# A change to a kernel

A Trainium2 kernel in Tile. Each change is traced through the code before it is run; then its result is given, and at the end why.

## The inputs

From the reference program:

~~~python
D_MODEL = 1024
BATCH = 1
SEQ = 1024
DEPTH = 1
MEM_LEN = 256
CHUNK = 128
SG_GROUPS = 8
SG_GROUP_DIM = 64
SG_WIDTH = SG_GROUPS * SG_GROUP_DIM
MLA_HEADS = 8
MLA_NOPE = 64
MLA_ROPE = 32
MLA_V = 64
MLA_QK = MLA_NOPE + MLA_ROPE
MLA_Q_RANK = 384
MLA_KV_RANK = 256
MLA_WIDTH = MLA_HEADS * MLA_V
MEM_HEADS = 4
MEM_HEAD_DIM = 128
MEM_WIDTH = MEM_HEADS * MEM_HEAD_DIM
N_BRANCH = 3
D_FF = 2816
ROPE_BASE = 10000.0
EPS = 1e-6
Q_BLOCK = 128
NEG = -1e30
COL_U = 0
COL_V = COL_U + SG_WIDTH
COL_CQ = COL_V + SG_WIDTH
COL_CKV = COL_CQ + MLA_Q_RANK
COL_KR = COL_CKV + MLA_KV_RANK
COL_QM = COL_KR + MLA_ROPE
COL_GATE = COL_QM + MEM_WIDTH
IN_COLS = COL_GATE + N_BRANCH * D_MODEL
kernel_name = "hybrid_gated_sgu_mla_memxattn_macaron"
_drawn_inputs = setup_inputs
def setup_inputs(seed: int = 0) -> dict:
    key = jax.random.key(seed)
    ks = iter(jax.random.split(key, 40))
    def nrm(shape, scale):
        return jax.random.normal(next(ks), shape, jnp.float32) * scale
    def gain(n):
        return 1.0 + nrm((DEPTH, n), 0.05)
    L = DEPTH
    d = D_MODEL
    x = nrm((BATCH, SEQ, d), 1.0)
    mem = nrm((BATCH, MEM_LEN, d), 1.0)
    offset = jax.random.randint(next(ks), (BATCH, 1), 0, 1024, dtype=jnp.int32)
    positions = offset + jnp.arange(SEQ, dtype=jnp.int32)[None, :]
    return {
        "x": x,
        "mem": mem,
        "positions": positions,
        "ffn1_norm": gain(d),
        "ffn1_w_gu": nrm((L, d, 2 * D_FF), d ** -0.5),
        "ffn1_w_down": nrm((L, D_FF, d), D_FF ** -0.5),
        "mix_norm": gain(d),
        "w_in": nrm((L, d, IN_COLS), d ** -0.5),
        "b_gate": nrm((L, N_BRANCH * d), 0.02),
        "sg_ln_g": gain(SG_WIDTH),
        "sg_ln_b": nrm((L, SG_WIDTH), 0.02),
        "sg_w": nrm((L, SG_GROUPS, CHUNK, CHUNK), 0.5 * CHUNK ** -0.5),
        "sg_b": 1.0 + nrm((L, SG_GROUPS, CHUNK), 0.1),
        "mla_cq_norm": gain(MLA_Q_RANK),
        "mla_w_uq": nrm((L, MLA_Q_RANK, MLA_HEADS * MLA_QK), MLA_Q_RANK ** -0.5),
        "mla_ckv_norm": gain(MLA_KV_RANK),
        "mla_w_ukv": nrm((L, MLA_KV_RANK, MLA_HEADS * (MLA_NOPE + MLA_V)), MLA_KV_RANK ** -0.5),
        "mla_q_norm": gain(MLA_QK),
        "mla_k_norm": gain(MLA_QK),
        "mem_norm": gain(d),
        "mem_w_kv": nrm((L, d, 2 * MEM_WIDTH), d ** -0.5),
        "mem_q_norm": gain(MEM_HEAD_DIM),
        "mem_k_norm": gain(MEM_HEAD_DIM),
        "w_branch_a": nrm((L, SG_WIDTH, d), SG_WIDTH ** -0.5),
        "w_branch_b": nrm((L, MLA_WIDTH, d), MLA_WIDTH ** -0.5),
        "w_branch_c": nrm((L, MEM_WIDTH, d), MEM_WIDTH ** -0.5),
        "w_out": nrm((L, d, d), d ** -0.5),
        "ffn2_norm": gain(d),
        "ffn2_w_gu": nrm((L, d, 2 * D_FF), d ** -0.5),
        "ffn2_w_down": nrm((L, D_FF, d), D_FF ** -0.5),
    }
def setup_inputs(seed=0):
    import zlib
    import numpy as np
    out = dict(_drawn_inputs(seed))
    spreads = {}
    factors = {'ffn1_norm': 2.752,
     'b_gate': 8.0,
     'sg_ln_g': 53.845,
     'sg_ln_b': 200.0,
     'mla_cq_norm': 8.0,
     'mla_ckv_norm': 8.0,
     'mla_q_norm': 8.0,
     'mla_k_norm': 8.0,
     'mem_norm': 8.0,
     'mem_q_norm': 8.0,
     'mem_k_norm': 8.0,
     'ffn2_norm': 3.354,
     'sg_b': 8.0}
    for name, (base, spread) in spreads.items():
        noise = np.random.default_rng([zlib.crc32(name.encode()), seed]).standard_normal(out[name].shape)
        drawn = base * np.exp(spread * noise) if base else spread * noise
        out[name] = __import__('jax').numpy.asarray(drawn.astype(out[name].dtype))
    for name, factor in factors.items():
        out[name] = (out[name] * factor).astype(out[name].dtype)
    return out
~~~

## The kernel

This version passes the check below. Parts that the changes do not touch are left out, as marked.

~~~python
from contextlib import ExitStack, nullcontext
import concourse.bass as bass
import concourse.tile as tile
from concourse import mybir
from concourse._compat import with_exitstack
from concourse.masks import make_identity
F32 = mybir.dt.float32
F32R = mybir.dt.float32r
BF16 = mybir.dt.bfloat16
I32 = mybir.dt.int32
ACT = mybir.ActivationFunctionType
ALU = mybir.AluOpType
AXX = mybir.AxisListType.X
P = 128
D = 1024
S = 1024
DT = D // P
NT = S // P
F = 2816
FT = F // P
SGW = 512
# ... lines 22 to 25 left out
QK = NOPE + ROPE
VD = 64
QR = 384
KVR = 256
MH = 4
MD = 128
ML = 256
EPS = 1e-6
# ... lines 34 to 40 stand in the diff
        self.tc, self.nc, self.a, self.out, self.last = tc, tc.nc, a, out, None
        pool = lambda name, bufs=1, **k: ctx.enter_context(tc.tile_pool(name=name, bufs=bufs, **k))
        self.const = pool("const")
        self.small = pool("small", 4)
        self.hp = pool("hp", 16)
        self.xp = pool("xp", 10)
        self.wp = pool("wp")
        self.tp = pool("tp")
        self.ps = pool("ps", 1, space=bass.MemoryType.PSUM)
        self.dram = pool("dram", 1, space=bass.MemoryType.DRAM)
    def h4(self, dt=F32):
        return self.hp.tile([P, 2, 512], dt, name="h4", tag="h", bufs=16)
    def hrows(self):
        t = [[self.h4(F32R) for _ in range(2)] for _ in range(DT // 2)]
        return [tuple(x[:, d % 2] for x in t[d // 2]) for d in range(DT)]
    def x4(self, dt=F32):
        return self.xp.tile([P, 2, 512], dt, name="x4", tag="x", bufs=10)
    def split_pair(self, room=None):
        return tuple((room or self.x4)(F32R).rearrange("p a w -> p (a w)") for _ in range(2))
    def raw(self):
        return self.wp.tile([P, D], F32, name="raw", tag="raw", bufs=3)
    def wide(self, tag):
        return self.wp.tile([P, D], F32R, name=tag, tag=tag, bufs=5)
    def row(self):
        return self.tp.tile([P, 512], F32, name="t", tag="t", bufs=6)
    def fetch(self, src, rooms=()):
        n, width = src.shape[1:]
        per, rooms = D // width, list(rooms)
        for k0 in range(0, n, per):
            m = min(per, n - k0)
            raw = rooms.pop(0)().rearrange("p a w -> p (a w)") if rooms else self.raw()
            raw = raw[:, :m * width]
            self.nc.sync.dma_start(raw, src[:, k0:k0 + m, :].rearrange("p k w -> p (k w)"))
            yield m, width, raw
    def load(self, src, tiles=None, **kw):
        return self.convert(self.fetch(src), tiles, **kw)
    def convert(self, fetched, tiles=None, pool=()):
        out, at = [], 0
        for m, width, raw in fetched:
            hi, lo = tiles() if tiles else (self.wide("whi"), self.wide("wlo"))
# ... lines 81 to 86 left out
    def mm(self):
        return self.pm.tile([P, 2, 512], F32, name="mm", tag="mm", bufs=2)
# ... lines 89 to 92 left out
    def bank(self):
        return self.ps.tile([P, 512], F32, name="bank", tag="b", bufs=4)
    def split(self, hi, lo, src, eng=None):
        self.nc.scalar.copy(hi, src)
        return (eng or self.nc.vector).tensor_tensor(lo, src, hi.bitcast(F32), op=ALU.subtract)
# ... lines 98 to 100 left out
    def split_gain(self, hi, lo, src, g):
        self.nc.scalar.activation(hi, src, ACT.Copy, scale=g)
        self.nc.vector.scalar_tensor_tensor(
            lo, in0=src, scalar=g, in1=hi.bitcast(F32), op0=ALU.mult, op1=ALU.subtract
# ... lines 105 to 109 left out
        self.last = mmul(out, s[1], m[0], start=False, stop=last, **kw)
# ... lines 111 to 144 left out
    def stat(self, nm, n):
        return self.small.tile([P, n], F32, name=nm, tag=nm)
# ... lines 147 to 150 left out
    def constants(self):
        nc, const = self.nc, self.const
        self.ident = const.tile([P, P], F32, name="ident")
# ... lines 154 to 156 left out
        warm = const.tile([P, 1], F32, name="warm")
# ... lines 158 to 160 left out
        for _ in range(9):
# ... lines 162 to 174 left out
    def late_constants(self):
        nc, a, const = self.nc, self.a, self.const
        def load(name, shape):
            t = const.tile(shape, F32, name="c_" + name)
            nc.sync.dma_start(t, a[name])
            return t
        self.b_gate = load("b_gate", [P, 3 * DT])
        self.g_mix, self.g_ffn2, self.g_mem = (load(n + "_norm", [P, DT]) for n in ("mix", "ffn2", "mem"))
        self.g_cq = load("mla_cq_norm", [P, QR // P])
        self.sg_b = load("sg_b", [P, SGG])
# ... lines 185 to 207 left out
    def rope_tables(self, rope_g, pos_i, inv):
# ... lines 209 to 241 left out
        for key, unit in (("h", 2**22), ("m", 2**11), ("i", 1)):
            c = Fraction(unit) / (2 * pi)
            c -= round(c)
            hi = Fraction(round(c * 2**12), 2**12)
# ... lines 246 to 301 left out
    def token_sums(self, acc, late=False, bank=None):
# ... lines 303 to 311 left out
    def norm_scale(self, r, late=False, bank=None):
        n = r.shape[-1]
        b = (bank or self.bank)()
        for t in range(n):
            i = self.nc.tensor.transpose(
                b[:, t * P:(t + 1) * P], r[:, t:t + 1].to_broadcast([P, P]), self.ident)
            if late and t == 0:
                self.after(i, self.last)
        self.final = i
        return b[:, :n * P]
# ... lines 322 to 326 left out
    def norm_put(self, hi, lo, x, g, scale):
        self.nc.vector.scalar_tensor_tensor(x, in0=x, scalar=g, in1=scale, op0=ALU.mult, op1=ALU.mult)
        self.split(hi, lo, x)
# ... lines 330 to 333 left out
    def to_feature(self, dst, srcs, gain=None):
        nc = self.nc
        b = self.bank()
        m = srcs[0].shape[-1]
        for k, s in enumerate(srcs):
            nc.tensor.transpose(b[:m, k * P:(k + 1) * P], s, self.ident)
        v = b[:m, :len(srcs) * P]
        if gain is None:
            self.split(dst[0], dst[1], v)
        else:
            self.split_gain(dst[0], dst[1], v, gain)
    def latent(self, h):
# ... lines 346 to 352 left out
        def c_q(hf):
            acc, cols = None, slice(hf * 512, hf * 512 + 512)
# ... lines 355 to 363 left out
        with tc.tile_pool(name="lat", bufs=1) as p:
            wkv = self.load(
# ... lines 366 to 396 left out
    def qkv(self, cq, ckv, krr, krs, eps):
# ... lines 398 to 401 left out
        T = 2
# ... lines 403 to 456 left out
    def branches(self, br, yt, sink):
        nc, a, w = self.nc, self.a, {}
        steps = [(dt, hf) for hf in range(2) for dt in range(3)]
        steps += [(dt, hf) for dt in range(3, DT) for hf in range(2)]
        def weights(d):
            if d not in w:
                x = self.load(a["w_branch"][br, d // 2])
                w[d // 2 * 2], w[d // 2 * 2 + 1] = x[:4], x[4:]
        weights(0)
        yield
        for n, (dt, hf) in enumerate(steps):
            for d, _ in steps[n:n + 2]:
                weights(d)
            sig = self.row()
            nc.sync.dma_start(sig, self.sig[br * DT + dt][:, hf])
            b = self.bank()
            self.branch(b, w[dt], yt, hf)
            sink(dt, hf, sig, b)
            yield
    def branch_pairs(self, br, yt, more, room, steps, sink):
        nc, a, w, t = self.nc, self.a, {}, {}
        for dt, hf in steps:
            if dt not in w:
                x = self.load(a["w_branch"][br, dt // 2])
                w[dt], w[dt + 1] = x[:4], x[4:]
            if dt not in t:
                t[dt] = [x() for x in ((self.x4, room) if room else (self.x4,) if dt % 2 == 0 else ())]
                for x, src in zip(t[dt], (self.sig[br * DT + dt], more[dt])):
                    nc.sync.dma_start(x, src)
            x = [x[:, hf] for x in t[dt]]
            for src in (self.sig[br * DT + dt], more[dt])[len(x):]:
                x.append(self.row())
                nc.sync.dma_start(x[-1], src[:, hf])
            sig, m = x
            b = self.bank()
            self.branch(b, w[dt], yt, hf)
            nc.vector.tensor_tensor(sig, sig, b, op=ALU.mult)
            nc.gpsimd.tensor_tensor(sig, sig, m, op=ALU.add)
            sink(dt, hf, t[dt][0] if room else sig)
    def branch(self, ps, wb, yt, hf):
        for j in range(4):
            self.mm3(ps, wb[j], tuple(x[:, hf * 512:hf * 512 + 512] for x in yt[j]), j == 0, j == 3)
    def gelu_rows(self, dst, h, w, pairs):
        gelu = lambda d, x: self.nc.scalar.activation(d, x, ACT.Gelu)
        ps = [self.mm() for _ in range(2)] if pairs else [self.bank() for _ in range(4)]
        for d in range(DT):
            for i in range(4):
# ... lines 504 to 510 stand in the diff
        if True:
            ln_g = self.bcast_row(p, "ln_g", a["sg_ln_g"], SGW)
            ln_b = self.bcast_row(p, "ln_b", a["sg_ln_b"], SGW)
            ws = self.raw().rearrange("p (g t) -> p g t", g=SGG)
            nc.sync.dma_start(ws, a["sg_w"])
            nc.gpsimd.affine_select(
                out=ws, in_=ws, compare_op=ALU.is_ge, fill=0.0, base=0,
                pattern=[[0, SGG], [1, P]], channel_multiplier=-1,
            )
# ... lines 520 to 535 stand in the diff
                    r = self.rms(mv[:, :, 1], 2, 1)
                    for k in range(2):
                        nc.vector.scalar_tensor_tensor(
                            v[:, k], in0=v[:, k], scalar=mv[:, k, 0:1], in1=ln_g, op0=ALU.subtract, op1=ALU.mult)
# ... lines 540 to 572 stand in the diff
    def head_norm(self, x, ps):
        nc = self.nc
        nh = 2 * MH
        ss = self.stat("hn_ss", nh)
        for k in range(2):
            sq = self.row()
            nc.scalar.activation(sq, ps[k], ACT.Square)
            nc.scalar.copy(x[:, k].rearrange("p h d -> p (h d)"), ps[k])
            nc.vector.tensor_reduce(
                ss[:, k * MH:(k + 1) * MH], sq.rearrange("p (h d) -> p h d", d=MD), axis=AXX, op=ALU.add)
# ... lines 583 to 585 left out
    def squares(self, srcs):
        nc = self.nc
        ts = [self.wide(n).bitcast(F32) for n in ("whi", "wlo")]
        for t, src in zip(ts, srcs):
            for rows, x in src:
                nc.sync.dma_start(t[rows].rearrange("p (a w) -> p a w", a=x.shape[1]), x)
        yield
        for t in ts:
# ... lines 594 to 599 stand in the diff
        v, row = self.nc.vector, self.row()
        v.tensor_tensor(row, t[:, :512], t[:, 512:], op=ALU.add)
        v.tensor_tensor(row[:, :ML], row[:, :ML], row[:, ML:], op=ALU.add)
        self.m_r = self.const.tile([P, ML // P], F32, name="m_r")
        v.tensor_copy(self.m_r, self.rms(self.token_sums(row[:, :ML]), ML // P, D))
    def query_squares(self, z, pair):
        half = lambda o: slice(o * P // 2, (o + 1) * P // 2)
        return self.squares([[(half(o), z[ZQ + 2 * pair + o][half(n)]) for o in range(2)] for n in range(2)])
    def query_roots(self, pair, t):
        nc = self.nc
        b = self.bank()[:, :NT * 2]
        for n in range(NT):
            nc.tensor.matmul(b[:, 2 * n:2 * n + 2], t[:, n * P:(n + 1) * P], self.pick, start=True, stop=True)
        if pair == 0:
            self.mq_r, self.mq_nr = (
                self.const.tile([P, NT * MH], F32, name=n).rearrange("p (t h) -> p t h", h=MH) for n in ("mq_r", "mq_nr"))
        c = slice(2 * pair, 2 * pair + 2)
        nc.vector.tensor_copy(self.mq_r[:, :, c], self.rms(b, NT * 2, MD).rearrange("p (t h) -> p t h", h=2))
        nc.gpsimd.tensor_scalar(self.mq_nr[:, :, c], self.mq_r[:, :, c], -1.0, None, op0=ALU.mult)
# ... lines 619 to 634 stand in the diff
        def product(w):
            ps = self.mm()
            for d in range(DT):
                for i in range(2):
# ... lines 639 to 647 stand in the diff
        for hh in range(0, MH, 2):
            self.to_feature(
                tuple(t[:, hh:hh + 2].rearrange("p h m -> p (h m)") for t in kt),
                [x[:, t, hh + k] for k in range(2) for t in range(2)], self.mk_g,
            )
        self.split(vv[0], vv[1], ps)
        return kt, vv
    def mem_queries(self, pair, rooms):
        out = []
        for o in range(2):
            qs = next(rooms)
            for t, src in zip(qs, self.mq[2 * pair + o]):
                self.nc.sync.dma_start(t.bitcast(F32), src)
            out.append(qs)
        return out
    def mem_attention(self, qt, rooms, kt, vv, filler):
# ... lines 664 to 666 left out
        def scores(i, k):
            t = 2 * i + k
            sc = self.mm().rearrange("p a (b m) -> p (a b) m", b=2)
            for hh in range(MH):
                self.mm3(
                    sc[:, hh], tuple(x[:, t * P:(t + 1) * P] for x in qt[hh]), tuple(x[:, hh] for x in kt),
                    True, True)
            mx = self.stat("m_mx", MH)
            nc.vector.tensor_reduce(mx, sc, axis=AXX, op=ALU.min)
            nc.vector.tensor_tensor(mx, mx, r[:, t], op=ALU.mult)
            pr = rooms[t % len(rooms)]
            sm = self.stat("m_sm", MH)
            for hh in range(MH):
                nc.scalar.activation(
                    pr[:, hh], sc[:, hh], ACT.Exp, bias=mx[:, hh:hh + 1], scale=nr[:, t, hh:hh + 1],
                    accum_out=sm[:, hh:hh + 1])
            rs = self.stat("m_rs", MH)
            nc.vector.reciprocal(rs, sm)
            nc.gpsimd.tensor_tensor(pr, pr, rs.unsqueeze(2).to_broadcast([P, MH, ML]), op=ALU.mult)
            st[i, k] = pr
        def turn(i, k):
            if k == 0:
                st[i] = [tuple(self.wide(n).rearrange("p (h q) -> p h q", h=MH) for n in ("whi", "wlo")) for _ in range(2)]
            pr = st.pop((i, k))
            for m in range(2):
                self.to_feature4(
                    tuple(t[:, :, k * P:(k + 1) * P] for t in st[i][m]),
                    [pr[:, hh, m * P:(m + 1) * P] for hh in range(MH)])
        def value(i):
            pt = st.pop(i)
            for pair in range(MH // 2):
                o = self.bank().rearrange("p (b q) -> p b q", b=2)
                for hh in (2 * pair, 2 * pair + 1):
                    for m in range(2):
                        s = tuple(t[:, m, hh * MD:(hh + 1) * MD] for t in vv)
                        self.mm3(o[:, hh % 2], s, tuple(t[:, hh] for t in pt[m]), m == 0, m == 1)
                for hh in (2 * pair, 2 * pair + 1):
                    self.split(*(t[:, 2 * i * P:2 * (i + 1) * P] for t in yt[hh]), o[:, hh % 2])
        S, T, V = scores, turn, value
# ... lines 706 to 714 stand in the diff
        return yt
    def to_feature4(self, dst, srcs):
        b = self.bank().rearrange("p (c t) -> p c t", c=4)
        for k, s in enumerate(srcs):
            self.nc.tensor.transpose(b[:, k], s, self.ident)
        self.split(dst[0], dst[1], b)
    def attention(self):
        nc, tc = self.nc, self.tc
        scale = QK ** -0.5
        vv = [self.h4(F32R).rearrange("p a (x s d) -> p (a x) s d", s=2, d=VD) for _ in range(NT)]
        for i in range(0, NT, 2):
            raw = self.raw().rearrange("p (t d) -> p t d", t=2)
            nc.sync.dma_start(raw, self.vd[:, i:i + 2])
            for t in range(2):
                v = vv[i + t]
                for o in range(2):
                    src = raw[:, t].rearrange("p (x o d) -> p x o d", o=2, d=VD)[:, :, o]
                    d = v.rearrange("p (x o) s d -> p x o s d", o=2)[:, :, o]
                    self.split(d[:, :, o], d[:, :, 1 - o], src)
        yt, st, qkt, pair, ysum, inv = [], {}, {}, {}, {}, {}
        with tc.tile_pool(name="att", bufs=1) as p:
            self.causal_mask(p)
            gq = self.stat("a_gq", 1)
            nc.gpsimd.tensor_scalar(gq[:QK], self.g_ev["q"], -scale, None, op0=ALU.mult)
            gain = {"q": gq[:QK], "k": self.g_ev["k"]}
            def prepare(h):
                if h % 2 == 0:
# ... lines 742 to 744 left out
                    yt.append(self.split_pair())
                qkt[h] = [tuple(x[:QK] for x in self.split_pair(self.h4)) for _ in range(2)]
                for i in range(0, NT, 4):
                    for n, dst in (("k", qkt[h][1]), ("q", qkt[h][0])):
                        yield
                        self.to_feature(
                            tuple(x[:, i * P:(i + 4) * P] for x in dst),
# ... lines 752 to 781 left out
            def turn(h, j):
                prs, out = st[h, j], []
                for c in range(j + 1):
                    if c % 2 == 0:
                        hi, lo = (self.wide(n).rearrange("p (c q) -> p c q", c=2) for n in ("whi", "wlo"))
                    b = self.bank()
                    order = (2 * c + 1, 2 * c)
                    for s, kk in enumerate(order):
                        for t in range(2):
                            if kk <= 2 * j + t:
                                at = (2 * s + t) * P
                                nc.tensor.transpose(b[:, at:at + P], prs[t][:, kk * P:(kk + 1) * P], self.ident)
                    dst = hi[:, c % 2], lo[:, c % 2]
# ... lines 795 to 801 left out
            def value(h, j):
# ... lines 803 to 816 left out
                if h % 2 and j % 2:
# ... lines 818 to 830 left out
                    cols = slice((j - 1) * 2 * P, (j + 1) * 2 * P)
# ... lines 832 to 849 left out
    def mixer(self, norm):
# ... lines 851 to 856 left out
        pairs = lambda n: [tuple(x[:, i] for x in norm.op[n][p]) for p in range(2) for i in range(2)]
# ... lines 858 to 870 left out
        first = [(d, f) for f in range(2) for d in range(4)]
# ... lines 872 to 877 left out
    def project(self, merged, norm, sink):
        nc, a = self.nc, self.a
        tasks = []
        for half in range(2):
            for c in range(DT):
                w = self.load(a["w_out"][c])
                b = self.bank()
                for k in range(DT):
                    self.mm3(b, w[k], merged[half][k], k == 0, k == DT - 1)
# ... lines 887 to 889 left out
                sink(half, c)
                if tasks:
                    tasks.pop(0)()
            tasks = norm.first() if half == 0 else tasks
        for t in tasks:
            t()
    def store(self, rows, half, c):
        cols = slice(half * 512, half * 512 + 512)
        n = 1 if half == 1 and c >= DT - 2 else 2
        if n == 1 or c % 2:
            self.nc.sync.dma_start(
                self.out[c - n + 1:c + 1, :, cols].rearrange("c p t -> p c t"),
                rows.t[half, c // 2][:, c % 2 - n + 1:c % 2 + 1])
    def run(self):
        nc, tc, a = self.nc, self.tc, self.a
        x1d, x2d = (self.dram.tile([2, DT // 2, P, 2, 512], F32, name=n) for n in ("x1d", "x2d"))
        def from_input(rows, half, p):
            cols = slice(half * 512, half * 512 + 512)
            nc.sync.dma_start(
                rows.take(half, p), a["x"][2 * p:2 * p + 2, :, cols].rearrange("c p t -> p c t"))
        def keep(dst, rows, half, c):
            if c % 2:
                nc.sync.dma_start(dst[half, c // 2], rows.t[half, c // 2])
        with tc.tile_pool(name="f1", bufs=1) as fp, self.banks("f1ps") as self.pm:
            self.constants()
            g_ffn1 = self.const.tile([P, DT], F32, name="g_ffn1")
            norm = OpNorm(self, Rows(self), lambda: g_ffn1, True)
            ffn = SwiGLU(self, a["ffn1_w_gu"], a["ffn1_w_down"], fp, norm, 1)
# ... lines 918 to 924 stand in the diff
            norm = OpNorm(self, rows, lambda: self.g_mix)
            gates = Gates(self, a["w_gate"], fp, norm)
            r0 = self.const.tile([P, 4], F32, name="r0")
            def sink(half, c):
                add = norm.square(half, c)
                keep(x1d, rows, half, c)
# ... lines 931 to 934 left out
            def turn():
                norm.turn(0)
                scale = self.row()
                nc.scalar.copy(scale, norm.s[0])
                norm.s[0] = scale
            do = lambda f, *x: lambda: f(*x)
            E = mybir.EngineType
            with tc.manual_schedule(engines={E.PE, E.SP, E.DVE, E.Activation}):
                ffn.down(
                    rows, lambda half, p: from_input(rows, half, p), sink,
                    {(5, 2): [do(norm.tokens, 0), root], (5, 3): [turn]},
                    {(1, 0): [do(gates.first, 0)], (1, 4): [do(gates.sums, 0)],
                     (5, 3): [do(norm.high, 0), do(norm.low, 0)], (5, 4): [do(norm.apart, 0), do(gates.first, 1)],
                     (5, 5): [do(norm.high, 1)], (6, 0): [do(norm.low, 1)], (6, 1): [do(norm.apart, 1)],
                     (6, 4): [do(gates.turned, 0), do(gates.sums, 1)]},
                    late)
                gates.units(
                    (0, 1), {0: gates.w0[0], 1: {}}, ([(1, "t")], [(0, "a")]),
                    [lambda: None, do(gates.fetch, 2, [self.x4, gates.w4])], third=(2, [self.x4, gates.w4], ()))
# ... lines 954 to 957 left out
        with tc.tile_pool(name="f2", bufs=1) as fp, self.banks("f2ps") as self.pm:
            rows = Rows(self)
            for half in range(2):
                for p in range(DT // 2):
                    nc.sync.dma_start(rows.take(half, p), x1d[half, p])
            norm = OpNorm(self, rows, lambda: self.g_ffn2)
            ffn = SwiGLU(self, a["ffn2_w_gu"], a["ffn2_w_down"], fp, norm, 2)
# ... lines 965 to 979 left out
class Rows:
    def __init__(self, k):
        self.k, self.t = k, {}
    def take(self, half, p):
        self.t[half, p] = t = self.k.x4()
        return t
    def __call__(self, half, c):
        return self.t[half, c // 2][:, c % 2]
class OpNorm:
    def __init__(self, k, rows, gain, scaled=False):
        self.k, self.x, self.t, self.gain, self.scaled = k, rows, rows, gain, scaled
        self.acc, self.r, self.s, self.op, self.rows = {}, {}, {}, {}, {}
# ... lines 992 to 1008 left out
    def sums(self, half):
# ... lines 1010 to 1024 left out
    def put(self, name, p, src, room=None):
        self.put_later(name, p, src, room)()
    def put_later(self, name, p, src, room=None):
        k = self.k
        hi, lo = ((room or k.h4)(F32R) for _ in range(2))
        self.op.setdefault(name, {})[p] = (hi, lo)
        return k.split_later(hi, lo, src)
    def first(self):
        return [lambda: self.sums(0), lambda: self.turn(0), lambda: self.part(0), lambda: self.part(1)]
    def high(self, p):
        self.rows[p] = [self.norm(0, 2 + p)]
    def low(self, p):
        b12 = self.norm(0, p)
        self.k.nc.vector.tensor_tensor(b12, self.rows[p][0], b12, op=ALU.subtract)
# ... lines 1039 to 1058 left out
class Seven:
    def __init__(self, k, w, pool, norm):
        self.k, self.nc, self.norm, self.w, self.pool = k, k.nc, norm, w, pool
        self.quad, self.made, self.mark, self.extra = {}, {}, None, []
# ... lines 1063 to 1066 left out
    def fetch(self, f, rooms=None):
# ... lines 1068 to 1071 left out
    def sums(self, f, rooms=None, order="3241"):
        for _ in self.sum_steps(f, rooms, order):
            pass
    def sum_steps(self, f, rooms=None, order="3241"):
# ... lines 1076 to 1087 left out
    def weights(self, f, part):
        d, low = self.weights_later(f, part)
        low()
        return d
    def weights_later(self, f, part):
        k, q = self.k, self.quad[f]
        src, names = {
            "a": (q[0], ("a11", "a12")), "s": (q[2:3], ("s2", "s1")), "t": (q[3:], ("s3", "s4")),
            "l": (q[1][:, :1], ("a22",))}[part]
        src, n = src[0] if part in "st" else src, len(names)
        hi, lo = (k.wide(x).rearrange("p (a w) -> p a w", a=2)[:, :n] for x in ("whi", "wlo"))
        return {x: (hi[:, i], lo[:, i]) for i, x in enumerate(names)}, k.split_later(hi, lo, src)
    def product(self, out, w, name, op, first=True, js=range(4)):
        for j in js:
            m = tuple(x[:, j % 2] for x in self.norm.op[op][j // 2])
            s = tuple(x[:, j * P:(j + 1) * P] for x in w[name])
            self.k.mm3(out, s, m, first and j == 0, j == 3, skip_group_check=True)
# ... lines 1105 to 1107 left out
        for _ in self.unit_steps(f):
            pass
    def unit_steps(self, f, after=False):
# ... lines 1111 to 1151 left out
    def units(self, fs, w=(), fill=((), ()), asides=(), turn=6, third=None, count=3):
# ... lines 1153 to 1182 left out
        def put(name, src, room=None):
# ... lines 1184 to 1213 left out
        f3, rooms, amid = third
# ... lines 1215 to 1237 left out
        for _ in range(3):
# ... lines 1239 to 1241 left out
        for _ in steps:
# ... lines 1243 to 1245 left out
        then.append(self.emit(g, 0, 0, p1[g], x[g], p1[g]))
        steps = self.unit_steps(f3, True)
        next(steps)
# ... lines 1249 to 1252 left out
        next(steps)
        self.emit(g, 1, 1, v1[g], y[g])
        next(steps)
# ... lines 1256 to 1259 left out
        for _ in steps:
            pass
class Gates(Seven):
    def __init__(self, k, w, pool, norm):
        super().__init__(k, w, pool, norm)
        self.z = [k.dram.tile([P, 2, 512], F32, name=f"gate{i}") for i in range(ZB)]
        self.q = k.dram.tile([MH, 2, P, S], F32, name="mq")
        self.o, self.w0, self.later = {}, {}, []
    def first(self, f):
        x4, w4, raw = self.k.x4, self.w4, self.raw
        self.fetch(f, ([raw, raw, raw, x4], [w4, w4, x4, x4])[f])
    def turned(self, f):
        self.w0[f] = self.weights(f, "t")
    def emit(self, f, i, half, row, ps, into=None):
        k, n = self.k, 2 * f + i
        if n not in self.o:
            self.o[n] = [(self.w4 if n == 3 else self.raw)(), 0]
        o = self.o[n]
        d = o[0][:, half]
        if row is not None:
            self.add(d, row, ps)
# ... lines 1281 to 1293 stand in the diff
        qs = k.wide("whi"), k.wide("wlo")
        k.split_gain(*qs, t.rearrange("p a w -> p (a w)"), k.gq_m)
        for x, q in zip(qs, self.q[head]):
# ... lines 1297 to 1311 stand in the diff
                        self.nc.sync.dma_start(norm.t.t[0, p], x1d[0, p])
                    norm.s[0] = k.norm_scale(r0)
                    for p in range(2):
                        norm.norm(0, p)
                self.extra += self.later[:1] + [lambda x=x: got.append(next(x)) for x in jobs.get(n, ())]
                del self.later[:1]
                steps = self.unit_steps(f)
                next(steps)
                if n in sums:
                    sums[n](got.pop())
                for _ in steps:
# ... lines 1323 to 1325 left out
class SwiGLU(Seven):
    KT = FT // 2
    def __init__(self, k, w_gu, w_down, pool, norm, n):
        super().__init__(k, w_gu, pool, norm)
        self.w_down, self.hid = w_down, {}
        self.td = {
            i: k.dram.tile([P, self.KT, 512], F32, name=f"td{i}_{n}")
# ... lines 1333 to 1340 left out
    def emit(self, f, i, half, row, ps, into=None):
        silu = lambda out, x: self.nc.scalar.activation(out, x, ACT.Silu)
        h = self.hidden(f)[:, 1 - half]
        if row is None:
            silu(h, ps)
        elif i == 0:
            c = self.k.row() if into is None else into
            self.add(c, row, ps)
            silu(c, c)
            return lambda: self.gate(f, 1, c)
        elif half == 0:
            self.add(h, row, ps)
# ... lines 1353 to 1355 left out
    def start(self, load_x, load_g):
        k, nc, norm, E = self.k, self.nc, self.norm, mybir.EngineType
        v = nc.vector
        bank = {0: [k.bank() for _ in range(2)], 1: [k.single() for _ in range(2)]}
        scale, gate, gains = [], [], []
# ... lines 1361 to 1382 left out
        def first(n):
            for t, i in zip(self.quad[0], (n, 1 - n)):
                at = 2 * (t is self.quad[0][1]) + i
# ... lines 1386 to 1405 left out
        with k.tc.manual_schedule(engines={E.PE, E.DVE, E.Activation, E.SP}):
# ... lines 1407 to 1429 left out
            w = {1: self.weights(1, "t")}
# ... lines 1431 to 1445 left out
            rows(1, range(DT))
            leave(1)
            self.sums(2)
            self.hid[3] = self.w4()
            def amid():
                finish()
                self.fetch(4, [k.x4] * 2)
            self.units(
                (1, 2), {**w, 2: {}}, ((), [(2, "t")]),
                [lambda: None, lambda: (keep(1), self.fetch(3, [k.x4] * 2))], 4, (3, None, [amid]), 0)
            self.spill(0, self.w4, v)
            self.spill(1, None, v)
    def spill(self, j, room=None, eng=None):
# ... lines 1459 to 1461 left out
        b11, b12, b21, b22 = h1[:, 0], h1[:, 1], h2[:, 0], h2[:, 1]
        sub = lambda d, x, y: (eng or nc.gpsimd).tensor_tensor(d, x, y, op=ALU.subtract)
        t1, t2, t3, t4 = ta[:, 0], ta[:, 1], tb[:, 0], tb[:, 1]
        sub(t1, b12, b11)
        sub(t2, b22, t1)
        sub(t3, b22, b12)
# ... lines 1468 to 1478 stand in the diff
    def down(self, rows, load, sink, pre={}, post={}, aside=iter(())):
        k, nc, KT = self.k, self.nc, self.KT
        A11, A21, A22, A12 = range(4)
        quad, r, x = [[] for _ in range(KT)], [], rows
        steps = [range(j, min(j + 2, KT)) for j in range(0, KT, 2)]
        last = len(steps) - 1
# ... lines 1485 to 1495 left out
        todo, ready, split, acts, late = list(order), {}, {}, {}, []
# ... lines 1497 to 1499 left out
        def fetch(n, s):
            js = steps[s]
            for i in loops[n][2]:
                for j in js:
                    if len(quad[j]) == i:
                        t = (k.h4 if i < 2 or j < 5 else self.w4)()
# ... lines 1506 to 1515 left out
        def prepare(n, s):
            i, js = loops[n][0], steps[s]
            m, t = len(js), ready.pop((n, s))
            wh, wl = (k.wide(y).rearrange("p (a w) -> p a w", a=2) for y in ("whi", "wlo"))
# ... lines 1520 to 1528 left out
        def loop(n):
            then = loops[n][3]
            banks, held = [(k.single if n % 2 else k.bank)() for _ in range(4)], []
            for s, js in enumerate(steps):
# ... lines 1533 to 1542 left out
                if (n, s) != order[-2]:
                    for c in range(4):
                        cols = slice(c * P, c * P + P)
# ... lines 1546 to 1566 left out
        def first(b):
            def f(c):
                if not r:
                    t = [self.w4() for _ in range(2)]
                    r.extend(t[i // 2][:, i % 2] for i in range(4))
                nc.scalar.activation(r[c], b[c], ACT.Copy, scale=0.5)
            return f
        def u2(b):
            def f(c):
                nc.vector.scalar_tensor_tensor(r[c], in0=b[c], scalar=0.5, in1=r[c], op0=ALU.mult, op1=ALU.add)
            return f
        def more(half, c0):
            def f(c):
                tt(x(half, c0 + c), x(half, c0 + c), r[c], op=ALU.add)
# ... lines 1581 to 1585 left out
            def f(c):
                add = sink(half, c0 + c)
                flush()
                if add:
                    late.append(add)
            return f
        plus = lambda b, half, c0: lambda c: acc(c0 + c, half, b[c])
        for _ in range(3):
# ... lines 1594 to 1596 left out
        plan(1, (2, 2), first(b))
# ... lines 1598 to 1615 left out
def layout(inputs):
    import numpy as np
    c = np.ascontiguousarray
    i = {k: np.asarray(v) for k, v in inputs.items()}
    r = {"x": c(i["x"].reshape(S, D).T).reshape(DT, P, S)}
    r["mem"] = c(i["mem"].reshape(ML, DT, P).transpose(2, 1, 0))
    r["positions"] = c(i["positions"].reshape(NT, P).T)
    r["inv_freq"] = (10000.0 ** (-np.arange(ROPE // 2) / (ROPE // 2))).astype(np.float32)
    def cols(w, width):
        k, n = w.shape
        return c(w.reshape(k // P, P, n // width, width).transpose(2, 1, 0, 3))
    for f in ("ffn1", "ffn2"):
        w = i[f + "_w_gu"].reshape(2, 4, P, 2, FT, P).transpose(4, 2, 3, 0, 1, 5)
        w = np.stack([w[:, :, 0, 0], w[:, :, 0, 1], w[:, :, 1, 1], w[:, :, 1, 0]], 2)
        r[f + "_w_gu"] = c(w.reshape(FT, P, 4, 512))
        r[f + "_w_down"] = i[f + "_w_down"].reshape(FT, P, D)
    for n in ("ffn1_norm", "mix_norm", "ffn2_norm", "mem_norm", "mla_cq_norm"):
# ... lines 1633 to 1644 stand in the diff
    for n in ("sg_ln_g", "sg_ln_b", "mla_ckv_norm", "mla_q_norm", "mla_k_norm"):
        r[n] = i[n].reshape(-1)
    r["sg_w"] = c(i["sg_w"].reshape(SGG, P, P).transpose(2, 0, 1))
    r["sg_b"] = c(i["sg_b"].reshape(SGG, P).T)
    w = cols(i["mla_w_uq"].reshape(QR, H * QK), H * QK // 2)
    r["mla_w_uq"] = c(w.transpose(1, 0, 2, 3).reshape(P, 2 * QR // P, H * QK // 2))
    r["mla_w_ukv"] = cols(i["mla_w_ukv"].reshape(KVR, H * (NOPE + VD)), H * (NOPE + VD) // 2)
    r["mem_w_kv"] = cols(i["mem_w_kv"].reshape(D, 2 * MH * MD), MH * MD)
    for n in ("mem_q_norm", "mem_k_norm"):
        r[n] = i[n].reshape(MD, 1)
    w = np.stack([cols(i["w_branch_" + n].reshape(-1, D), P) for n in "abc"])
    r["w_branch"] = c(w.reshape(3, DT // 2, 2, P, 4, P).transpose(0, 1, 3, 2, 4, 5)).reshape(3, DT // 2, P, 8, P)
    r["w_out"] = cols(i["w_out"].reshape(D, D), P)
    return r
def kernel(**inputs):
    import numpy as np
# ... lines 1661 to 1666 left out
    for name, arr in layout(inputs).items():
        arrays[f"in_{name}_dram"] = arr
        aps[name] = nc.dram_tensor(
            f"in_{name}_dram", arr.shape, _mybir.dt.from_np(arr.dtype), kind="ExternalInput"
        ).ap()
    out = nc.dram_tensor("out_0_dram", (DT, P, S), F32, kind="ExternalOutput").ap()
# ... lines 1673 to 1675 left out
    return np.ascontiguousarray(r.results[0]["out_0_dram"].reshape(D, S).T).reshape(1, S, D)
~~~

## The check

Each version is built for the chip and then run in the instruction-level simulator with its race detector on. The run must end, and the outputs must be finite and agree with the reference within bounds. A version can fail by a data race, a semaphore race, a deadlock, NaN or inf, wrong values, a read of memory that it has not written, or a refusal by the build. The simulator fills memory that was never written with NaN and refuses most reads of bytes that still belong to an earlier tile. Tile gives a tile its slot at its first write; tiles of one tag take their slots in the order in which the code first writes them, while other ready work may be reordered; a deadlock over slots is found when the kernel is built.

## Change 1, to the kernel above

~~~diff
--- before.py
+++ after.py
@@ -34,7 +34,8 @@
 NEG = -1e30
 MAGIC = 1.5 * 2.0**23
 ZQ = 3 * DT
-ZB = ZQ + MH
+ZU = ZQ + MH
+ZB = ZU + SGW // P
 RSQRT = 1573622528.0
 class Kernel:
     def __init__(self, ctx, tc, a, out):
@@ -504,7 +505,7 @@
                 b = ps[i // 2][:, i % 2] if pairs else ps[i]
                 self.mm3(b, tuple(x[:, i * P:(i + 1) * P] for x in h[d]), w[d], d == 0, d == DT - 1)
         for i, b in enumerate(ps):
-            gelu(dst[:, 2 * i:2 * i + 2] if pairs else dst[:, i], b)
+            gelu(dst[i] if pairs else dst[i // 2][:, i % 2], b)
     def sgu(self, h, p, sink):
         nc, a, tc = self.nc, self.a, self.tc
         v8 = lambda tag, dt=F32R: p.tile([P, 4, SGW], dt, name=tag, tag=tag, bufs=2)
@@ -520,16 +521,16 @@
             whi, wlo = (x.rearrange("p (g t) -> p g t", g=SGG) for x in self.split_pair())
             self.split(whi, wlo, ws)
             w = self.load(a["w_v"])
-            vs = []
-            for hf in range(2):
+            vs, yt = [], []
+            def take(hf):
                 vhi, vlo = (v8(n) for n in ("v_hi", "v_lo"))
                 vs.append((vhi, vlo))
-                rows = p.tile([P, 4, SGW], F32, name="u")
+                rows = [(self.h4 if hf else self.x4)() for _ in range(2)]
                 self.gelu_rows(rows, h[hf], w, hf == 0)
                 for i in range(0, 4, 2):
                     st = self.small.tile([P, 2, 6], F32, name="bn", tag="bn")
                     mv = self.small.tile([P, 2, 2], F32, name="mv", tag="mv")
-                    v = rows[:, i:i + 2]
+                    v = rows[i // 2]
                     for k in range(2):
                         nc.vector.bn_stats(st[:, k], v[:, k])
                         nc.vector.bn_aggr(mv[:, k], st[:, k])
@@ -540,33 +541,35 @@
                         nc.vector.scalar_tensor_tensor(
                             v[:, k], in0=v[:, k], scalar=r[:, k:k + 1], in1=ln_b, op0=ALU.mult, op1=ALU.add)
                     self.split(vhi[:, i:i + 2], vlo[:, i:i + 2], v)
-            w = self.load(a["w_u"])
-            yt = [self.split_pair() for _ in range(4)]
-            for hf in range(2):
-                u, v = p.tile([P, 4, SGW], F32, name="u"), vs[hf]
-                if hf:
-                    mt = self.mem_rows()
-                    branch = self.branches(0, yt, sink)
-                    next(branch)
-                self.gelu_rows(u, h[hf], w, hf == 0)
-                if hf:
-                    nc.scalar.activation(self.stat("warm", 1), u[:, 3, SGW - 1:], ACT.Exp)
-                    rooms = [v8(n).rearrange("p (a b) w -> p a (b w)", a=2) for n in ("v_hi", "v_lo")]
-                    late = self.mem_queries(1, iter([tuple(x[:, i] for x in rooms) for i in range(2)]))
-                    queries = self.mem_queries(0, iter(lambda: self.split_pair(self.h4), None)) + late
+            def mix(hf):
+                if not yt:
+                    yt.extend(self.split_pair() for _ in range(4))
+                m, v = p.tile([P, 4, SGW], F32, name="u"), vs[hf]
                 for g in range(SGG):
                     b = self.bank()[:, :4 * SGW // SGG].rearrange("p (c d) -> p c d", c=4)
                     cols = slice(g * SGW // SGG, (g + 1) * SGW // SGG)
                     self.mm3(b, (whi[:, g], wlo[:, g]), tuple(x[:, :, cols] for x in v), True, True)
-                    nc.vector.scalar_tensor_tensor(
-                        u[:, :, cols], in0=b, scalar=self.sg_b[:, g:g + 1], in1=u[:, :, cols],
-                        op0=ALU.add, op1=ALU.mult)
+                    nc.scalar.activation(m[:, :, cols], b, ACT.Identity, bias=self.sg_b[:, g:g + 1])
                 for j in range(4):
-                    self.to_feature(
-                        tuple(t[:, hf * 512:hf * 512 + 512] for t in yt[j]),
-                        [u[:, c, j * P:(j + 1) * P] for c in range(4)],
-                    )
-            kv = self.mem_kv(mt, lambda n: [next(branch) for _ in range(n)])
+                    u = self.row()
+                    nc.sync.dma_start(u, self.z[ZU + j][:, hf])
+                    b = self.bank()
+                    for c in range(4):
+                        nc.tensor.transpose(b[:, c * P:(c + 1) * P], m[:, c, j * P:(j + 1) * P], self.ident)
+                    nc.vector.tensor_tensor(u, u, b, op=ALU.mult)
+                    self.split(*(t[:, hf * 512:hf * 512 + 512] for t in yt[j]), u)
+            take(0)
+            mt = self.mem_rows()
+            take(1)
+            nc.scalar.activation(self.stat("warm", 1), vs[1][0][:, 3, SGW - 1:].bitcast(F32), ACT.Exp)
+            mix(0)
+            rooms = [v8(n).rearrange("p (a b) w -> p a (b w)", a=2) for n in ("v_hi", "v_lo")]
+            late = self.mem_queries(1, iter([tuple(x[:, i] for x in rooms) for i in range(2)]))
+            kv = self.mem_kv(mt)
+            queries = self.mem_queries(0, iter(lambda: self.split_pair(self.h4), None)) + late
+            mix(1)
+            branch = self.branches(0, yt, sink)
+            next(branch)
             rooms = [v8(n, F32) for n in ("v_hi", "v_lo")]
             rooms = [x.rearrange("p (a h) (b m) -> p a (h b) m", a=2, b=2)[:, k] for x in rooms for k in range(2)]
             return self.mem_attention(queries, rooms, *kv, branch)
@@ -594,6 +597,34 @@
             nc.scalar.activation(t, t, ACT.Square)
         nc.gpsimd.tensor_tensor(ts[0], ts[0], ts[1], op=ALU.add)
         yield ts[0]
+    def rounded(self, src, dst, scaled=None):
+        nc = self.nc
+        hi, lo = self.wide("whi"), self.wide("wlo")
+        x = lo.bitcast(F32)
+        nc.sync.dma_start(x.rearrange("p (a w) -> p a w", a=src.shape[1]), src)
+        yield
+        if scaled:
+            scaled(x)
+        self.split(hi, lo, x)
+        for d, t in zip(dst, (hi, lo)):
+            nc.sync.dma_start(d, t.bitcast(F32))
+        yield
+    def weight_jobs(self):
+        self.wkv = self.dram.tile([2, 4, 2, P, D], F32, name="wkv")
+        return [self.rounded(self.a["mem_w_kv"][g][:, 2 * c:2 * c + 2], self.wkv[g, c])
+                for g in range(2) for c in range(4)]
+    def row_jobs(self):
+        self.mrows = self.dram.tile([2, 2, P, D], F32, name="mrows")
+        def scaled(n):
+            def f(x):
+                scale = self.norm_scale(self.m_r)
+                for c in range(4):
+                    at = slice(c * ML, c * ML + ML)
+                    self.nc.vector.scalar_tensor_tensor(
+                        x[:, at], in0=x[:, at], scalar=self.g_mem[:, 4 * n + c:4 * n + c + 1], in1=scale,
+                        op0=ALU.mult, op1=ALU.mult)
+            return f
+        return [self.rounded(self.a["mem"][:, 4 * n:4 * n + 4], self.mrows[n], scaled(n)) for n in range(2)]
     def mem_squares(self):
         return self.squares([[(slice(0, P), self.a["mem"][:, 4 * n:4 * n + 4])] for n in range(2)])
     def mem_root(self, t):
@@ -619,16 +650,12 @@
     def mem_rows(self):
         views = lambda ts: [t[:, i].rearrange("p (c m) -> p c m", m=ML)[:, c]
                             for t in ts for i in range(2) for c in range(2)]
-        x4 = [self.h4() for _ in range(2)]
-        x, hi, lo = views(x4), *(views([self.h4(F32R) for _ in range(2)]) for _ in range(2))
-        for n, t in enumerate(x4):
-            self.nc.sync.dma_start(
-                t.rearrange("p a (b m) -> p (a b) m", b=2), self.a["mem"][:, 4 * n:4 * n + 4])
-        scale = self.norm_scale(self.m_r, late=True, bank=lambda: self.mm()[:, 0])
-        for c in range(DT):
-            self.norm_put(hi[c], lo[c], x[c], self.g_mem[:, c:c + 1], scale)
-        return hi, lo
-    def mem_kv(self, mt, fill):
+        ts = [[self.h4(F32R) for _ in range(2)] for _ in range(2)]
+        for t, src in zip(ts, self.mrows):
+            for x, y in zip(t, src):
+                self.nc.sync.dma_start(x.bitcast(F32).rearrange("p a w -> p (a w)"), y)
+        return [views([t[i] for t in ts]) for i in range(2)]
+    def mem_kv(self, mt):
         nc, a = self.nc, self.a
         kt, vv = (tuple(self.h4(F32R) for _ in range(2)) for _ in range(2))
         kt = tuple(t.rearrange("p a (b m) -> p (a b) m", b=2) for t in kt)
@@ -639,9 +666,16 @@
                     s = tuple(x[d][:, i * P:(i + 1) * P] for x in mt)
                     self.mm3(ps[:, i], s, w[d], d == 0, d == DT - 1)
             return ps
-        fill(3)
-        ps = product(self.load(a["mem_w_kv"][0]))
-        w = self.load(a["mem_w_kv"][1])
+        def weights(g):
+            out = []
+            for c in range(4):
+                ts = self.wide("whi"), self.wide("wlo")
+                for t, src in zip(ts, self.wkv[g, c]):
+                    nc.sync.dma_start(t.bitcast(F32), src)
+                out += [tuple(t[:, i * 512:i * 512 + 512] for t in ts) for i in range(2)]
+            return out
+        ps = product(weights(0))
+        w = weights(1)
         x = self.h4().rearrange("p a (h d) -> p a h d", h=MH)
         self.head_norm(x, [ps[:, 0], ps[:, 1]])
         ps = product(w)
@@ -706,9 +740,9 @@
         F = lambda: next(filler, None)
         yt = [self.split_pair(self.h4) for _ in range(MH)]
         for f, *x in (
-                (S, 0, 0), (F,), (S, 0, 1), (F,), (F,), (T, 0, 0), (S, 1, 0), (F,), (T, 0, 1), (S, 1, 1), (F,),
-                (V, 0), (F,), (T, 1, 0), (S, 2, 0), (F,), (T, 1, 1), (S, 2, 1), (F,), (V, 1), (F,), (T, 2, 0),
-                (S, 3, 0), (F,), (T, 2, 1), (S, 3, 1), (F,), (V, 2), (T, 3, 0), (F,), (T, 3, 1), (F,), (V, 3)):
+                (F,), (F,), (S, 0, 0), (F,), (S, 0, 1), (F,), (F,), (T, 0, 0), (S, 1, 0), (F,), (T, 0, 1), (S, 1, 1),
+                (F,), (V, 0), (F,), (T, 1, 0), (S, 2, 0), (F,), (T, 1, 1), (S, 2, 1), (F,), (V, 1), (F,), (T, 2, 0),
+                (S, 3, 0), (F,), (T, 2, 1), (S, 3, 1), (F,), (V, 2), (F,), (T, 3, 0), (F,), (T, 3, 1), (F,), (V, 3)):
             f(*x)
         for _ in filler:
             pass
@@ -918,7 +952,7 @@
             ffn.start(
                 lambda half, p: from_input(norm.t, half, p),
                 lambda: nc.sync.dma_start(g_ffn1, a["ffn1_norm"]))
-            ffn.up(4)
+            ffn.up(4, self.weight_jobs())
             late = self.late_constants()
             next(late)
             rows = Rows(self)
@@ -1281,13 +1315,15 @@
             ps = d
         if n < ZQ:
             self.nc.scalar.activation(d, ps, ACT.Sigmoid, bias=k.b_gate[:, n:n + 1])
+        elif n >= ZU:
+            self.nc.scalar.activation(d, ps, ACT.Gelu)
         elif row is None:
             self.nc.scalar.copy(d, ps)
         o[1] += 1
         if o[1] == 2:
             t = self.o.pop(n)[0]
             self.nc.sync.dma_start(self.z[n], t)
-            if n >= ZQ:
+            if ZQ <= n < ZU:
                 self.later.append(lambda: self.parts(n - ZQ, t))
     def parts(self, head, t):
         k = self.k
@@ -1297,15 +1333,17 @@
             self.nc.sync.dma_start(q, x.bitcast(F32))
     def run(self, x1d, r0):
         k, norm, x4, w4 = self.k, self.norm, self.k.x4, self.w4
-        last, queries = ZQ // 2 - 1, (ZQ // 2, ZQ // 2 + 1)
+        units = [3, 4, ZQ // 2, 5, 6, ZQ // 2 + 1, *range(7, ZQ // 2), ZU // 2, ZU // 2 + 1]
         rows, pairs, got = k.mem_squares(), [k.query_squares(self.z, p) for p in range(2)], []
-        jobs = {0: [rows], 1: [rows], 4: [pairs[0]], 5: [pairs[0]], 7: [pairs[1]], 8: [pairs[1]]}
-        sums = {2: k.mem_root, 6: lambda t: k.query_roots(0, t), 9: lambda t: k.query_roots(1, t)}
+        mem = k.row_jobs()
+        jobs = {0: [rows], 1: [rows], 4: [mem[0]], 5: [mem[0], pairs[0]], 6: [pairs[0]], 7: [mem[1]],
+                8: [mem[1], pairs[1]], 9: [pairs[1]]}
+        sums = {2: k.mem_root, 7: lambda t: k.query_roots(0, t), 10: lambda t: k.query_roots(1, t)}
         E = mybir.EngineType
         with k.tc.manual_schedule(engines={E.PE}):
-            for n, f in enumerate([3, 4, queries[0], 5, 6, queries[1], *range(7, last + 1)]):
+            for n, f in enumerate(units):
                 self.fetch(f, [x4] * 4 if n % 2 == 0 else [x4, w4, x4, w4])
-                if f == last:
+                if f == units[-1]:
                     k.w_cq = list(k.fetch(k.a["w_cq"], [x4, x4]))
                     for p in range(2):
                         norm.t.t[0, p] = w4()
@@ -1468,11 +1506,13 @@
         sub(t4, b21, t2)
         for n, t in (("b11", b11), ("b21", b21), ("b22", b22), ("t3", t3), ("t1", t1), ("t2", t2), ("t4", t4)):
             nc.sync.dma_start(self.td[n][:, j], t)
-    def up(self, first):
+    def up(self, first, jobs=()):
         with self.k.tc.manual_schedule(engines={mybir.EngineType.PE}):
             for f in range(first, FT):
                 if f not in self.quad:
                     self.fetch(f)
+                for x in jobs[(f - first) // 2:][:1]:
+                    self.extra.append(lambda x=x: next(x))
                 self.unit(f)
                 if f % 2 and f < FT - 1:
                     self.spill(f // 2)
@@ -1633,12 +1673,12 @@
         r[n] = c(i[n].reshape(-1, P).T)
     w = i["w_in"].reshape(D, -1)
     at = 0
-    r["w_u"], at = cols(w[:, at:at + SGW], SGW)[0], at + SGW
+    w_u, at = w[:, at:at + SGW], at + SGW
     r["w_v"], at = cols(w[:, at:at + SGW], SGW)[0], at + SGW
     r["w_cq"], at = c(cols(w[:, at:at + QR], P).transpose(1, 0, 2, 3)).reshape(P, -1, P), at + QR
     r["w_ckv"], at = cols(w[:, at:at + KVR + ROPE], KVR + ROPE)[0], at + KVR + ROPE
     w_qm, at = w[:, at:at + MH * MD], at + MH * MD
-    w = np.concatenate([w[:, at:], w_qm], 1).reshape(2, 4, P, ZB // 2, 2, P).transpose(3, 2, 4, 0, 1, 5)
+    w = np.concatenate([w[:, at:], w_qm, w_u], 1).reshape(2, 4, P, ZB // 2, 2, P).transpose(3, 2, 4, 0, 1, 5)
     w = np.stack([w[:, :, 0, 0], w[:, :, 0, 1], w[:, :, 1, 1], w[:, :, 1, 0]], 2)
     r["w_gate"] = c(w.reshape(ZB // 2, P, 4, 512))
     r["b_gate"] = c(i["b_gate"].reshape(3 * DT, P).T)
~~~

### Trace

1. The hunks in the diff's order:
- Constants: ZU = 28, ZB = 32.
- `gelu_rows`: indexes `dst` as a list of two tiles.
- `sgu`: `take`/`mix` replace the v and u loops. Tags x, h, u, v_hi, v_lo, t, and banks.
- `rounded`, `weight_jobs`, `row_jobs`: new DRAM tiles `wkv` and `mrows`, through whi/wlo.
- `mem_rows`, `mem_kv`: read those DRAM tiles; `fill` goes.
- `mem_attention`: F turns are moved.
- `run`: `up(4, jobs)`.
- `Gates.emit`, `Gates.run`: Gelu units 14 and 15, new job table.
- `up`: one job step per unit.
- `layout`: `w_u` is joined to `w_gate`.

2. Layout. The concatenated columns are 3072 + 512 + 512 = 4096 = 16·2·128, so `reshape(2, 4, P, ZB // 2, 2, P)` holds. Block n is 2f+i: gates 0..23, queries 24..27, u 28..31. `self.z` has ZB = 32 tiles. `units` is 3, 4, 12, 5, 6, 13, 7..11, 14, 15, thirteen entries; 0 to 2 are handled before. Every block is produced once, and `parts` gets only heads 0..3 through `ZQ <= n < ZU`.

3. `emit` for u. With a row, `add(d, row, ps)` fills d and `ps = d`; Gelu then works in place in SBUF. Without a row it reads PSUM. Both halves raise `o[1]` to 2 and the store follows. Gelu is legal on ScalarE from either memory. The bias-free columns match the old u.

4. Weight jobs. `up` runs f = 4..21; `(f - first) // 2` gives 0,0,1,1,...,7,7,8,8. There are eight jobs, and index 8 yields an empty slice. Each generator gets exactly two steps: the load of lo, then split and stores. Exhaustion is not reached. For g=0, c=0 the source is [P,2,512] and lo is viewed with a=2, 1024 columns. Consumption of `extra` is in lines left out.

5. In-place split in `rounded`: ACT copies x into hi, then DVE writes lo from x minus hi, with lo the same bytes as x at identical indices. Elementwise identical overlap is safe; Tile orders copy, subtract and both DMAs. hi is first written in the second step and so takes its slot there. One lo held over a unit leaves four wlo slots to cycle, and the instructions that touch it are on ACT, DVE and DMA, so the hold likely closes.

6. Row jobs. `m_r` is set by `mem_root` at n=2. `mem[0]` loads at n=4 and scales at n=5; `mem[1]` at n=7 and 8. `norm_scale` gives two transposes, 256 columns of PSUM. `scalar_tensor_tensor` takes x from SBUF and scale from PSUM, one PSUM tensor, legal. `g_mem[:, 4 * n + c]` matches feature block 4n+c. The extra bank is taken on a manually ordered PE; how many of the four banks a unit holds at that point stands in lines left out.

7. `got.pop()`. n=0 appends None, n=1 a tile, n=2 pops the tile. n=4 appends None; n=5 None, None; n=6 the pair-0 tile. At n=7 `mem[1]` also appends None. Does the pop see it? `sums[n](got.pop())` follows the first `next(steps)`; whether `extra` runs before that yield is not printed. If it runs later, the tile pops correctly. At n=10 no job is present, and the pair-1 tile from n=9 is on top. This stays an open point at n=7.

8. Query data. Unit 12 ends around n=2 and is read at n=5; unit 13 at n=5 is read at n=8. Both writes precede the reads.

9. `sgu` slots, tag x (10): the `ws` split holds 2; take(0) rows hold 2 and are released by the split before `yt` takes 8 in mix(0). 2 + 8 = 10, as before. Tag h (16): after take(0) half 0 is finished; if h holds 8 tiles per half, 8 + 4 mem rows + 2 rows of take(1) = 14. The old code reached 8 + 6. Later kt 2, vv 2, queries 4 and attention yt 8 make 16, with mt and x released.

10. v_hi/v_lo, two each: vs[0], vs[1], then `rooms` after mix(0) has used vs[0]; the F32 rooms come after mix(1) has used vs[1]. Tag u: `m` of mix(1) waits for the transposes of mix(0) only. No cycle appears.

11. `mix` arithmetic. Trip g=0: b[token, chunk, 64], `Identity` with bias `sg_b` into m. j=0: four [128,128] transposes fill b[feature, c·128+t], multiplied by z[28][:, hf], 512 tokens in the same order. One PSUM input; the result is finite and equal to u·(mix+b). j=3 reads z[31]. Is `self.z` an attribute of the kernel object? Printed readers there use `self.sig` and `self.mq`; their assignment is in lines left out, so the name cannot be settled.

12. `mem_rows` and `mem_kv`. A views entry is tile n, half i, block c: feature 4n+2i+c, the layout written. `wkv[g, c]` returns hi and lo for two 512-wide rows, eight per g. w_v holds 4 of 5 wide pairs until take(1); weights(0) then cycles behind it, and weights(1) behind the first product. PE order serves both.

13. Filler. Branch 0 has 6 + 10 = 16 steps. The old count was 3 + 13; the new one is 6 + 5 + 5 = 16. Weights hold at most 2 wide pairs and a turn 2, within 5. `yt` is complete after mix(1), before the first F.

14. `mem_rows` drops `late=True`, which tied the transposes after `self.last`; data order now comes from the DRAM tile writes, tracked by Tile, so no wait guarding data is lost. The Trainium skill's DMA page requires a completion wait between a write and its read, and Tile supplies it.

15. Forecast. No fault follows from printed lines. The riskiest new access is the read-back of `wkv` and `mrows`, closed by completed two-step generators ahead of the reads and tracked DRAM dependencies. The remaining doubts are `self.z`, the n=7 pop and the added bank. A pass is expected.

Verdict before the run: it passes the check (chance of passing: 73 in 100).

### Result

The version produced NaN or inf.

~~~text
NonfiniteError: dt.float32@v_hi_8831_set+2047:[[2048, 128], [1, 1]]_acted has 12 nonfinite elements, 9.375%
~~~

## Trying a fix

The message names the activation output for `v_hi`, a view of 128 partitions and one element. Its pitch 2048 is 4·512 and its offset 2047 is 3·512 + 511, so it is `vs[1][0][:, 3, SGW - 1:]`, the input of the `warm` Exp. 12 of 128 is 9.375%. Before the change that Exp read a Gelu output of `u`, which is small. The changed line reads v after its layer norm: `take` multiplies by `ln_g`, about 53.845, and adds `ln_b`. A normalized value above about 1.65 gives more than 88.7, where fp32 Exp is inf. The input itself is finite. A repair must bound the argument and keep the read of v, which places the Exp after the Gelus. A small `scale` on this one line does both. No other printed Exp takes an unshifted operand.

~~~diff
--- before.py
+++ after.py
@@ -562,5 +562,5 @@
             mt = self.mem_rows()
             take(1)
-            nc.scalar.activation(self.stat("warm", 1), vs[1][0][:, 3, SGW - 1:].bitcast(F32), ACT.Exp)
+            nc.scalar.activation(self.stat("warm", 1), vs[1][0][:, 3, SGW - 1:].bitcast(F32), ACT.Exp, scale=2.0**-10)
             mix(0)
             rooms = [v8(n).rearrange("p (a b) w -> p a (b w)", a=2) for n in ("v_hi", "v_lo")]
~~~

A normalized row of 512 values stays within about 22.6, so with this gain |v| stays below roughly 2000 and the scaled argument below 2; Exp is finite. Tiles, slots and dependencies stay the same. The build already accepted `self.z`, the pop at n=7 and the slot order. What remains is a second fault that the stop hid after `take(1)`: `mix`, the read-backs of `wkv` and `mrows`, or bounds on the outputs. Their arithmetic traces correctly. Chance of passing: 90 in 100.

The patched version passed the check.

The pass confirms that the one scaled operand caused the failure and that no second fault was hidden; the patched version was not run on a chip. The patch makes the argument small enough for a finite Exp and gives up nothing. No printed line reads the `warm` result, so the outputs are the same with and without the patch, and for them it only quiets the check. "A repair must bound the argument and keep the read of v" is too strong: a warm Exp inside `take`, on the Gelu rows before `ln_g` is applied, would read another small operand.

## Why change 1 failed

The deciding rule is `out = func(scale * in + bias)` from the Trainium skill's ScalarE page, taken with the check's rule on NaN or inf. Before the change, the operand `u[:, 3, SGW - 1:]` was a plain Gelu output of a projection of normed rows, which stayed small.

On a chip the inf would land in a fresh `warm` tile that no printed line reads, so outputs would not change; only the checker objects.

The trace in hindsight. No step visited the warm line. Step 1 passes over it with "`take`/`mix` replace the v and u loops", and steps 9 to 11 treat `sgu` only as slots and mix arithmetic. The likely assumption was that an instruction whose result is unused cannot fail, although the message shows that an intermediate value counts.

The removed line beside the added one showed the operand moving from Gelu output to `vs[1][0]`. The two operations in `take` with `ln_g` and `ln_b`, together with `'sg_ln_g': 53.845`, gave the size, and `ACT.Exp` the limit.

Step 11's "the result is finite" concerns the product only and covered nothing here. Step 15's "No fault follows from printed lines" missed an operand, factors and function that are all printed, and its riskiest access, `wkv` and `mrows`, was the wrong place. Its doubts (`self.z`, the pop at n=7, the added bank) stand equally in the patched version, which differs only by `scale=2.0**-10`, so none of them failed the check. The recount of 16 filler steps in step 13 holds.

To carry over. When a table-warming activation is moved to a different operand, bound that operand with the actual input factors against the function's fp32 range, even if its result is never read.
